# A change to a kernel

A Trainium2 kernel in raw Bass. Each change is traced through the code before it is run; then its result is given, and at the end why.

## The inputs

From the reference program:

~~~python
D_MODEL = 1024
BATCH = 1
SEQ = 512
DEPTH = 1
CHUNK = 64
EPS = 1e-6
D_MIX = D_MODEL
ATT_HEADS = 8
ATT_KV_HEADS = 2
ATT_HEAD_DIM = 64
ATT_REP = ATT_HEADS // ATT_KV_HEADS
WINDOW = 128
WIN_CHUNKS = WINDOW // CHUNK
ATT_WIDTH = ATT_HEADS * ATT_HEAD_DIM
KV_WIDTH = ATT_KV_HEADS * ATT_HEAD_DIM
SGU_WIDTH = D_MIX - ATT_WIDTH
SGU_GROUPS = 4
SGU_GROUP_DIM = SGU_WIDTH // SGU_GROUPS
SGU_LEN = 128
IN_WIDTH = ATT_WIDTH + 2 * KV_WIDTH + 2 * SGU_WIDTH
PEER_HEADS = 8
N_KEYS = 128
N_EXPERTS = N_KEYS * N_KEYS
PEER_TOPK = 16
D_KEY = 256
D_HALF = D_KEY // 2
PEER_TOKEN_BLOCK = 128
kernel_name = "hybrid_swa_sink_gmlp_peer_block"
_drawn_inputs = setup_inputs
def setup_inputs(seed: int = 0) -> dict:
    key = jax.random.key(seed)
    ks = jax.random.split(key, 20)
    D = D_MODEL
    nrm = lambda k, shape, s: jax.random.normal(k, shape, jnp.float32) * s
    gain = lambda k: 1.0 + nrm(k, (DEPTH, D), 0.05)
    return {
        "x": nrm(ks[0], (BATCH, SEQ, D), 1.0),
        "c": nrm(ks[1], (BATCH, D), 1.0),
        "w_ada": nrm(ks[2], (DEPTH, D, 6 * D), 0.5 * D ** -0.5),
        "b_ada": nrm(ks[3], (DEPTH, 6 * D), 0.01),
        "g_pre_mix": gain(ks[4]),
        "g_post_mix": gain(ks[5]),
        "g_pre_ffn": gain(ks[6]),
        "g_post_ffn": gain(ks[7]),
        "w_in": nrm(ks[8], (DEPTH, D, IN_WIDTH), D ** -0.5),
        "attn_sinks": nrm(ks[9], (DEPTH, ATT_HEADS), 1.0),
        "sgu_norm": 1.0 + nrm(ks[10], (DEPTH, SGU_WIDTH), 0.05),
        "sgu_w": nrm(ks[11], (DEPTH, SGU_GROUPS, SGU_LEN, SGU_LEN), SGU_LEN ** -0.5),
        "sgu_b": 1.0 + nrm(ks[12], (DEPTH, SGU_GROUPS, SGU_LEN), 0.1),
        "w_out": nrm(ks[13], (DEPTH, D_MIX, D), D_MIX ** -0.5),
        "peer_query": nrm(ks[14], (DEPTH, D, PEER_HEADS * D_KEY), D ** -0.5),
        "peer_keys": nrm(ks[15], (DEPTH, PEER_HEADS, 2, N_KEYS, D_HALF), D_HALF ** -0.5),
        "peer_down": nrm(ks[16], (DEPTH, N_EXPERTS, D), D ** -0.5),
        "peer_up": nrm(ks[17], (DEPTH, N_EXPERTS, D), D ** -0.5),
    }
def setup_inputs(seed=0):
    import zlib
    import numpy as np
    out = dict(_drawn_inputs(seed))
    spreads = {}
    factors = {'g_post_ffn': 4.136, 'attn_sinks': 4.288}
    for name, (base, spread) in spreads.items():
        noise = np.random.default_rng([zlib.crc32(name.encode()), seed]).standard_normal(out[name].shape)
        drawn = base * np.exp(spread * noise) if base else spread * noise
        out[name] = __import__('jax').numpy.asarray(drawn.astype(out[name].dtype))
    for name, factor in factors.items():
        out[name] = (out[name] * factor).astype(out[name].dtype)
    return out
~~~

## The kernel

This version passes the check below. Parts that the changes do not touch are left out, as marked.

~~~python
from contextlib import ExitStack
import concourse.bass as bass
from concourse import mybir
F32 = mybir.dt.float32
F32R = mybir.dt.float32r
U32 = mybir.dt.uint32
ALU = mybir.AluOpType
ACT = mybir.ActivationFunctionType
AXX = mybir.AxisListType.X
P = 128
D = 1024
T = 512
KT = D // P
NB = T // P
HEADS, KV_HEADS, HD = 8, 2, 64
CHUNK = 64
ATT = HEADS * HD
KVW = KV_HEADS * HD
SGU = D - ATT
GROUPS = SGU // P
IN_W = ATT + 2 * KVW + 2 * SGU
K_AT, V_AT = ATT, ATT + KVW
U_AT, SV_AT = ATT + 2 * KVW, ATT + 2 * KVW + SGU
PH = 8
TOPK = 16
KEYS = 128
TILES = KEYS
EPS = 1e-6
LOWEST = -3.0e38
ADA_COLUMN_A = [2, 3, 0, 1]
ADA_ROW_1 = [4, 5]
ADA_COLUMN_B = [8, 9, 6, 7]
ADA_ROW_2 = [10, 11]
ADA_ORDER = ADA_COLUMN_A + ADA_ROW_1 + ADA_COLUMN_B + ADA_ROW_2
ADA_SLOTS = 3
SH1, SC1, SH2, SC2 = 0, 8, 24, 32
ROW_C, ROW_B, ROW_G1, ROW_G2, ROWS = 0, 8, 56, 64, 72
Z_SV, Z_U, Z_K, Z_Q, Z_V, Z_VS, Z_JOBS = 0, 4, 8, 9, 13, 14, 15
Z_BANKS = [5, 6, 7, 1, 2, 3, 4]
HEAD_STEPS = 3 * 20 + 5
TB = 8
GROUP = 2
class Chain:
    def __init__(self, eng, sem):
        self.eng, self.sem, self.base, self.n = eng, sem, 0, 0
    def mark(self, ins):
        ins.then_inc(self.sem, 1)
        self.n += 1
    def wait(self):
        self.eng.wait_ge(self.sem, self.base + self.n)
    def link(self, ins):
        self.mark(ins)
        self.wait()
    def enter(self, turn, per_turn):
        self.before, self.per_turn = self.base + self.n, per_turn
        self.base, self.n = turn * per_turn + self.before, 0
    def leave(self, turns):
        assert self.n == self.per_turn, self.n
        self.base, self.n = self.before + turns * self.per_turn, 0
class Region:
    def __init__(self, nc, start, limit):
        self.nc, self.at, self.limit = nc, start, limit
# ... lines 63 to 70 left out
def build_block(nc, x, c, w_ada, b_ada, g_pre_mix, g_post_mix, g_pre_ffn, g_post_ffn, w_in, attn_sinks,
                sgu_norm, sgu_w, sgu_b, w_out, peer_query, peer_keys, peer_down, peer_up, out):
    ctx = ExitStack()
    with ctx:
        def sem(name):
            return ctx.enter_context(nc.semaphore(name))
        base, limit = -(-nc.sbuf_base // 32) * 32, nc.sbuf_usable_end
        kept = Region(nc, base, limit)
        ident = kept("ident", [P])
# ... lines 80 to 86 left out
        svsum = kept("svsum", [NB])
        x1 = kept("x1", [NB, D])
        gg2 = kept("gg2", [D])
        h2_at = kept.at
        h2hi = kept("h2hi", [KT, T], F32R)
        h2lo = kept("h2lo", [KT, T], F32R)
        rest_at = kept.at
# ... lines 94 to 102 left out
        HTW = CHUNK + T
# ... lines 104 to 112 left out
        wT = r("wT", [GROUPS, P])
        c_col = r("c_col", [KT])
        c_bc = r("c_bc", [KT, P])
        sgub = r("sgub", [GROUPS, P])
        sgun = r("sgun", [SGU])
        sinks = r("sinks", [HEADS])
        amax = r("amax", [HEADS])
        asum = r("asum", [HEADS])
        asink = r("asink", [HEADS])
        rows = r("rows", [P])
        sgw = r("sgw", [GROUPS, P])
        ajunk = sgw[:].rearrange("p g i -> p (g i)")
        r = Region(nc, hT_at, w_in_at)
        s_sb = [r(f"s_sb{i}", [HEADS, P]) for i in range(2)]
        pT = [r(f"pT{i}", [HEADS, P]) for i in range(2)]
        r = Region(nc, w_in_at, ada_at)
# ... lines 129 to 131 left out
        xn2 = r("xn2", [NB, D])
# ... lines 133 to 139 left out
        htmp = [r(f"htmp{i}", [T]) for i in range(2)]
# ... lines 141 to 152 left out
        best = r("best", [NB, PH, TOPK])
        bsum = r("bsum", [NB, PH])
        pick = r("pick", [3, NB, PH, TOPK])
        r = Region(nc, rest_at, w_in_at)
        pickT = r("pickT", [3, T])
        onehot2 = [r(f"onehot2_{i}", [TB, KEYS]) for i in range(2)]
        gated1 = [r(f"gated1_{i}", [TB, KEYS]) for i in range(2)]
        r = Region(nc, r.at, limit)
        stage = [r(f"stage{i}", [KEYS, P]) for i in range(2)]
        r = Region(nc, rest_at, limit)
        y = r("y", [NB, D])
        down = [r(f"down{i}", [D]) for i in range(2)]
        up = [r(f"up{i}", [D]) for i in range(2)]
        gate = [r(f"gate{i}", [T]) for i in range(2)]
        dhi = [r(f"dhi{i}", [KT, P], F32R) for i in range(2)]
        dlo = [r(f"dlo{i}", [KT, P], F32R) for i in range(2)]
        uhi = [[r(f"uhi{g}{i}", [D], F32R) for i in range(GROUP)] for g in range(2)]
        ulo = [[r(f"ulo{g}{i}", [D], F32R) for i in range(GROUP)] for g in range(2)]
        gel = [r(f"gel{i}", [T]) for i in range(2)]
        acts = [r(f"acts{i}", [T]) for i in range(2)]
        ahi = [[r(f"ahi{g}{i}", [T], F32R) for i in range(GROUP)] for g in range(2)]
        alo = [[r(f"alo{g}{i}", [T], F32R) for i in range(GROUP)] for g in range(2)]
        junk = r("junk", [D])
        bank = [ctx.enter_context(nc.psum_tensor(f"bank{i}", [P, 512], F32)) for i in range(8)]
        gates_dram = nc.dram_tensor("gates_dram", [TILES, KEYS, T], F32).ap()
        x_v = x[0].rearrange("(b p) d -> b p d", p=P)
        out_v = out[0].rearrange("(b p) d -> b p d", p=P)
        ada_v = w_ada[0].rearrange("(k p) n -> p k n", p=P)
# ... lines 181 to 186 left out
        def row(ap):
            return ap.broadcast_to([P] + list(ap.shape[1:]))
        def one(view, n):
            return view[bass.ds(n, 1)].rearrange("o p m -> (o p) m")
# ... lines 191 to 195 left out
        stored = [sem(f"stored{i}") for i in range(2)]
        down_in = [sem(f"down_in{i}") for i in range(2)]
        up_in = [sem(f"up_in{i}") for i in range(2)]
        gate_in = [sem(f"gate_in{i}") for i in range(2)]
        out_done = sem("out_done")
        ident_ok, zeros_ok = sem("ident_ok"), sem("zeros_ok")
        pe_rows, pe_wT, ada_used, pe_h1, pe_z = (sem(n) for n in ("pe_rows", "pe_wT", "ada_used", "pe_h1", "pe_z"))
        pe_s, pe_pt, pe_o, pe_sgu, pe_mix = (sem(n) for n in ("pe_s", "pe_pt", "pe_o", "pe_sgu", "pe_mix"))
        pe_keys, pe_h2, pe_q, pe_sc, pe_pick = (sem(n) for n in ("pe_keys", "pe_h2", "pe_q", "pe_sc", "pe_pick"))
        pe_g, pe_t, pe_d, pe_u = (sem(n) for n in ("pe_g", "pe_t", "pe_d", "pe_u"))
        act_silu, act_ss, act_root, act_h1, act_z, act_sv = (
            sem(n) for n in ("act_silu", "act_ss", "act_root", "act_h1", "act_z", "act_sv"))
        act_s, act_exp, act_pt, act_o = (sem(n) for n in ("act_s", "act_exp", "act_pt", "act_o"))
        act_keys, act_h2, act_wq, act_q, act_sc, act_gexp, act_pick, act_g = (
            sem(n) for n in ("act_keys", "act_h2", "act_wq", "act_q", "act_sc", "act_gexp", "act_pick", "act_g"))
        act_dhi, act_uhi, act_gelu, act_ahi = (sem(n) for n in ("act_dhi", "act_uhi", "act_gelu", "act_ahi"))
        dve = sem("dve")
        dve_c, dve_ms, dve_xn1, dve_mod, dve_h1, dve_wT = (
            sem(n) for n in ("dve_c", "dve_ms", "dve_xn1", "dve_mod", "dve_h1", "dve_wT"))
        dve_center, dve_vn, dve_sgu, dve_sub, dve_p, dve_gg = (
            sem(n) for n in ("dve_center", "dve_vn", "dve_sgu", "dve_sub", "dve_p", "dve_gg"))
        dve_mix, dve_x1, dve_xn2, dve_htmp, dve_h2 = (
            sem(n) for n in ("dve_mix", "dve_x1", "dve_xn2", "dve_htmp", "dve_h2"))
        dve_top, dve_pair, dve_sel, dve_bsub, dve_pick, dve_hot = (
            sem(n) for n in ("dve_top", "dve_pair", "dve_sel", "dve_bsub", "dve_pick", "dve_hot"))
        dve_dlo, dve_act, dve_alo, dve_y = (sem(n) for n in ("dve_dlo", "dve_act", "dve_alo", "dve_y"))
        pool_wq, pool_hit, pool_ulo, pool = (sem(n) for n in ("pool_wq", "pool_hit", "pool_ulo", "pool"))
        block = ctx.enter_context(nc.Block())
        @block.sync
        def _(sp):
# ... lines 226 to 257 left out
            def load_wq(h, s):
                sp.dma_start(wq[s][:], wq_v[:, :, bass.ds(h * 256 + s * P, P)]).then_inc(wq_in[s], 16)
# ... lines 260 to 263 left out
                    sp.wait_ge(act_wq, 2 * h - 1 + s)
                    sp.wait_ge(pool_wq, 2 * h - 1 + s)
                    load_wq(h, s)
            for b in range(NB):
                sp.wait_ge(act_g, (b + 1) * (P // 4))
                sp.dma_start(gates_dram[:, :, b * P:(b + 1) * P].rearrange("i p t -> p i t"),
                             stage[b % 2][:]).then_inc(stored[b % 2], 16)
            for s in range(2):
                sp.wait_ge(stored[s], 16 * NB // 2)
            def load_tile(n, s):
                sp.dma_start(down[s][:], one(down_v, n)).then_inc(down_in[s], 16)
                sp.dma_start(up[s][:], one(up_v, n)).then_inc(up_in[s], 16)
                sp.dma_start(gate[s][:], one(gates_dram, n)).then_inc(gate_in[s], 16)
# ... lines 277 to 292 left out
        def _(gp):
            gp.memset(ident[:], 0.0).then_inc(pool, 1)
            gp.iota(iota[:], pattern=[[1, P]], base=0, channel_multiplier=0,
                    allow_small_or_imprecise_dtypes=True).then_inc(ident_ok, 1)
            gp.wait_ge(pool, 1)
            gp.affine_select(out=ident[:], in_=ident[:], compare_op=ALU.not_equal, fill=1.0, base=0,
                             pattern=[[-1, P]], channel_multiplier=1).then_inc(ident_ok, 1)
            gp.wait_ge(ident_ok, 2)
            gp.memset(hT[:, :, 0:CHUNK], 0.0).then_inc(zeros_ok, 1)
            gp.wait_ge(zeros_ok, 1)
            gp.memset(kT[:, 0:CHUNK], 0.0).then_inc(zeros_ok, 1)
            gp.wait_ge(zeros_ok, 2)
            gp.memset(wT[CHUNK:P, :, 0:CHUNK], 0.0).then_inc(zeros_ok, 1)
            def split_wq(h):
                for s in range(2):
                    gp.wait_ge(act_wq, 2 * h + s + 1)
                    gp.tensor_tensor(wqlo[s][:], wq[s][:], wqhi[s][:].bitcast(F32), ALU.subtract).then_inc(pool_wq, 1)
            def weigh_hits(h):
                gp.wait_ge(dve_pair, 2 * h + 2)
                for s in range(2):
                    gp.tensor_tensor(hit[s][:], hit[s][:],
                                     topf[:, s].unsqueeze(2).broadcast_to([P, NB, TOPK, TOPK]),
                                     ALU.mult).then_inc(pool_hit, 1)
            split_wq(0)
            with gp.Fori(1, PH) as h:
                split_wq(h)
                weigh_hits(h - 1)
            weigh_hits(PH - 1)
            gp.wait_ge(stored[0], 16 * NB // 2)
            gp.wait_ge(stored[1], 16 * NB // 2)
            def split_up(i, g):
                for s in range(2):
                    n = 2 * i + s
                    gp.wait_ge(act_uhi, n + 1)
                    gp.tensor_tensor(ulo[g][s][:], up[s][:], uhi[g][s][:].bitcast(F32), ALU.subtract).then_inc(pool_ulo, 1)
            with gp.Fori(0, TILES // (2 * GROUP)) as i:
                for g in range(2):
                    split_up(2 * i + g, g)
        @block.scalar
        def _(act):
            act.dma_start(sgw[:], sgu_w[0].rearrange("g i j -> i g j")).then_inc(misc_in, 16)
# ... lines 334 to 419 left out
            for j in range(KT):
                act.wait_ge(dve_htmp, j + 1)
                act.activation(h2hi[:, j, :], htmp[j % 2][:], ACT.Copy).then_inc(act_h2, 1)
            def head(h, first=False):
                for s in range(2):
                    act.wait_ge(wq_in[s], 16 * h + 16)
                    if not first:
                        act.wait_ge(pe_q, 2 * h)
                    act.activation(wqhi[s][:], wq[s][:], ACT.Copy).then_inc(act_wq, 1)
                for s in range(2):
                    act.wait_ge(pe_q, 2 * h + s + 1)
                    if not first:
                        act.wait_ge(pe_sc, 2 * h)
                    act.activation(pqT[s][:], bank[1 + s][:], ACT.Copy).then_inc(act_q, 1)
                for s in range(2):
                    act.wait_ge(pe_sc, 2 * h + s + 1)
                    if not first:
                        act.wait_ge(dve_top, h)
                    act.activation(score[s][:].rearrange("p b k -> p (b k)"), bank[3 + s][:],
                                   ACT.Copy).then_inc(act_sc, 1)
# ... lines 440 to 444 left out
                           pick[:, 2].rearrange("p b h k -> p (b h k)"), ACT.Exp).then_inc(act_gexp, 1)
            for k in range(3):
                act.wait_ge(pe_pick, k + 1)
                act.activation(pickT[:, k, :], bank[5 + k][:], ACT.Copy).then_inc(act_pick, 1)
            for b in range(NB):
                if b >= 2:
                    act.wait_ge(stored[b % 2], 16)
                with act.Fori(0, P // (2 * TB)) as i:
# ... lines 453 to 457 left out
                                bank[1 + 2 * u + s][:].rearrange("p (t i) -> p t i", t=4),
                                ACT.Copy).then_inc(act_g, 1)
            for s in range(2):
                act.wait_ge(stored[s], 16 * NB // 2)
            def down_hi(n, s):
                for k in range(2):
                    act.wait_ge(pe_t, 2 * n + k + 1)
                    act.activation(dhi[s][:, 4 * k:4 * k + 4, :].rearrange("p k e -> p (k e)"), bank[k][:],
                                   ACT.Copy).then_inc(act_dhi, 1)
            def tile(i, g, s, first=False, second=False, last=False):
                n = 2 * i + s
                if not last:
                    down_hi(n + 1, 1 - s)
                if not first and not second:
                    act.wait_ge(pe_u, 8 * (i - 1))
                act.wait_ge(up_in[s], 16 * i + 16)
                act.activation(uhi[g][s][:], up[s][:], ACT.Copy).then_inc(act_uhi, 1)
                act.wait_ge(pe_d, n + 1)
                if not first:
                    act.wait_ge(dve_act, n - 1)
                act.activation(gel[s][:], bank[2 + s][:], ACT.Gelu).then_inc(act_gelu, 1)
                act.wait_ge(dve_act, n + 1)
                act.activation(ahi[g][s][:], acts[s][:], ACT.Copy).then_inc(act_ahi, 1)
            down_hi(0, 0)
            for g in range(2):
                for s in range(2):
                    tile(g, g, s, first=g == 0, second=g == 1)
            with act.Fori(1, TILES // 4 - 1) as i:
                for g in range(2):
                    for s in range(2):
                        tile(2 * i + g, g, s)
            for g in range(2):
                for s in range(2):
                    tile(TILES // 2 - 2 + g, g, s, last=g == 1 and s == 1)
            for b in range(NB):
                act.wait_ge(dve_y, 8 * (TILES // 2))
                act.activation(junk[:], y[:, b, :], ACT.Square, accum_out=ssq[:, 24 + b:25 + b]).then_inc(act_ss, 1)
                act.wait_ge(act_ss, NB + 3 * NB + b + 1)
            act.wait_ge(dve_ms, 3 + 2 * NB)
            act.activation(root[:, 16:20], ssq[:, 24:28], ACT.Sqrt).then_inc(act_root, 1)
        @block.vector
        def _(ve):
            ch = Chain(ve, dve)
            def mean_square(dst, src, width):
                return ve.tensor_scalar(dst, src, 1.0 / width, EPS, ALU.mult, ALU.add)
# ... lines 503 to 615 left out
            for j in range(KT + 1):
                if j < KT:
                    ve.wait_ge(pe_h2, j + 1)
                    if j >= 2:
                        ve.wait_ge(dve_h2, j - 1)
                    ve.tensor_scalar(htmp[j % 2][:], bank[1 + j % 4][:], scale2[:, j:j + 1],
                                     modc[:, SH2 + j:SH2 + j + 1], ALU.mult, ALU.add).then_inc(dve_htmp, 1)
                if j >= 1:
                    ve.wait_ge(act_h2, j)
# ... lines 625 to 687 left out
            ch.link(ve.reciprocal(bsum[:], bsum[:]))
            ve.tensor_tensor(pick[:, 2], best[:], bsum[:].unsqueeze(3).broadcast_to([P, NB, PH, TOPK]),
                             ALU.mult).then_inc(dve_pick, 1)
            ve.wait_ge(act_pick, 3)
            def hot_rows(m, u):
                tokens = bass.ds(m * TB, TB)
                ve.tensor_tensor(onehot2[u][:], iota[:].unsqueeze(1).broadcast_to([P, TB, KEYS]),
                                 pickT[:, 1, tokens].unsqueeze(2).broadcast_to([P, TB, KEYS]), ALU.is_equal).then_inc(dve_hot, 1)
                for k in range(TB):
                    ve.tensor_scalar(gated1[u][:, k, :], iota[:], pickT[:, 0, bass.ds(m * TB + k, 1)],
                                     pickT[:, 2, bass.ds(m * TB + k, 1)], ALU.is_equal, ALU.mult).then_inc(dve_hot, 1)
            for u in range(2):
                hot_rows(u, u)
            with ve.Fori(1, T // (2 * TB)) as i:
                for u in range(2):
                    ve.wait_ge(pe_g, 4 * i + 2 * u - 2)
                    hot_rows(2 * i + u, u)
            for s in range(2):
                ve.wait_ge(stored[s], 16 * NB // 2)
            ch.link(ve.memset(y[:], 0.0))
            def down_lo(n, s):
                if n is not None:
                    ve.wait_ge(pe_d, n - 1)
                for k in range(2):
                    ve.wait_ge(act_dhi, 2 * (0 if n is None else n) + k + 1)
                    part = slice(4 * k, 4 * k + 4)
                    ve.tensor_tensor(dlo[s][:, part, :].rearrange("p k e -> p (k e)"), bank[k][:],
                                     dhi[s][:, part, :].rearrange("p k e -> p (k e)").bitcast(F32),
                                     ALU.subtract).then_inc(dve_dlo, 1)
            def add_y(i, q):
                ve.wait_ge(pe_u, 8 * i + q + 1)
                part = y[:, q // 2, (q % 2) * 512:(q % 2) * 512 + 512]
                ve.tensor_tensor(part, part, bank[4 + q % 4][:], ALU.add).then_inc(dve_y, 1)
            def tile(i, g, s, first=False, last=False):
                n = 2 * i + s
                if not last:
                    down_lo(n + 1, 1 - s)
                if not first:
                    for q in range(4 * s, 4 * s + 4):
                        add_y(i - 1, q)
                ve.wait_ge(act_gelu, n + 1)
                ve.wait_ge(gate_in[s], 16 * i + 16)
                if not first:
                    ve.wait_ge(dve_alo, n - 1)
                ve.tensor_tensor(acts[s][:], gel[s][:], gate[s][:], ALU.mult).then_inc(dve_act, 1)
                ve.wait_ge(act_ahi, n + 1)
                ve.tensor_tensor(alo[g][s][:], acts[s][:], ahi[g][s][:].bitcast(F32), ALU.subtract).then_inc(dve_alo, 1)
            down_lo(None, 0)
            for g in range(2):
                for s in range(2):
                    tile(g, g, s, first=g == 0)
            with ve.Fori(1, TILES // 4 - 1) as i:
                for g in range(2):
                    for s in range(2):
                        tile(2 * i + g, g, s)
            for g in range(2):
                for s in range(2):
                    tile(TILES // 2 - 2 + g, g, s, last=g == 1 and s == 1)
            for q in range(8):
                add_y(TILES // 2 - 1, q)
            ve.wait_ge(act_ss, NB + 3 * NB + NB)
            mean_square(ssq[:, 24:28], ssq[:, 24:28], D).then_inc(dve_ms, 1)
            ve.wait_ge(act_root, 2 + 2 * NB + 1)
# ... lines 751 to 757 left out
        def _(pe):
# ... lines 759 to 900 left out
                    last = pe.transpose(bank[5 + m % 2][:, k * P:(k + 1) * P], keys[:, 4 * m + k, :], ident[:])
                last.then_inc(pe_keys, 1)
            pe.wait_ge(dve_xn2, NB)
            for j in range(KT):
                if j >= 4:
                    pe.wait_ge(dve_htmp, j - 3)
                for b in range(NB):
                    last = pe.transpose(bank[1 + j % 4][:, b * P:(b + 1) * P], xn2[:, b, j * P:(j + 1) * P], ident[:])
                last.then_inc(pe_h2, 1)
            pe.wait_ge(act_h2, KT)
            pe.wait_ge(dve_h2, KT)
            pe.wait_ge(act_keys, 4)
            def head(h, first=False):
                for s in range(2):
                    pe.wait_ge(act_wq, 2 * h + s + 1)
                    pe.wait_ge(pool_wq, 2 * h + s + 1)
                    for k in range(KT):
                        pe.matmul(bank[1 + s][:], wqhi[s][:, k, :], h2hi[:, k, :], start=k == 0, stop=False)
                        pe.matmul(bank[1 + s][:], wqhi[s][:, k, :], h2lo[:, k, :], start=False, stop=False)
                        last = pe.matmul(bank[1 + s][:], wqlo[s][:, k, :], h2hi[:, k, :], start=False, stop=k == KT - 1)
                    last.then_inc(pe_q, 1)
                for s in range(2):
                    pe.wait_ge(act_q, 2 * h + s + 1)
                    if not first:
                        pe.wait_ge(act_sc, 2 * h)
                    for b in range(NB):
                        last = pe.matmul(bank[3 + s][:, b * P:(b + 1) * P], pqT[s][:, b * P:(b + 1) * P],
                                         keysT[:, bass.ds(2 * h + s, 1), :].rearrange("p o k -> p (o k)"),
                                         start=True, stop=True)
                    last.then_inc(pe_sc, 1)
# ... lines 931 to 933 left out
            pe.wait_ge(dve_pick, 1)
            pe.wait_ge(dve_sel, 2 * PH)
            for k in range(3):
                for b in range(NB):
                    last = pe.transpose(bank[5 + k][:, b * P:(b + 1) * P], pick[:, k, b].rearrange("p h k -> p (h k)"), ident[:])
                last.then_inc(pe_pick, 1)
            def gate_products(m, u, first=False):
                pe.wait_ge(dve_hot, 9 * m + 9)
                for s in range(2):
                    if not first:
                        pe.wait_ge(act_g, 2 * m + s - 3)
                    for k in range(4):
                        last = pe.matmul(bank[1 + 2 * u + s][:, k * P:(k + 1) * P], onehot2[u][:, 4 * s + k, :],
                                         gated1[u][:, 4 * s + k, :], start=True, stop=True)
                    last.then_inc(pe_g, 1)
            for u in range(2):
                gate_products(u, u, first=True)
            with pe.Fori(1, T // (2 * TB)) as i:
                for u in range(2):
                    gate_products(2 * i + u, u)
            def transpose_down(n, s, first=False):
                pe.wait_ge(down_in[s], 8 * (n - s) + 16)
                for k in range(2):
                    if not first:
                        pe.wait_ge(dve_dlo, 2 * n + k - 1)
                    for q in range(4):
                        at = (4 * k + q) * P
                        last = pe.transpose(bank[k][:, q * P:(q + 1) * P], down[s][:, at:at + P], ident[:])
                    last.then_inc(pe_t, 1)
            def multiply_down(n, s, first=False):
                pe.wait_ge(dve_dlo, 2 * n + 2)
                if not first:
                    pe.wait_ge(act_gelu, n - 1)
                for k in range(KT):
                    pe.matmul(bank[2 + s][:], dhi[s][:, k, :], h2hi[:, k, :], start=k == 0, stop=False)
                    pe.matmul(bank[2 + s][:], dhi[s][:, k, :], h2lo[:, k, :], start=False, stop=False)
                    last = pe.matmul(bank[2 + s][:], dlo[s][:, k, :], h2hi[:, k, :], start=False, stop=k == KT - 1)
                last.then_inc(pe_d, 1)
            def multiply_up(i, g, q, first=False):
                if q < 4 and not first:
                    pe.wait_ge(dve_y, 8 * i + q - 3)
                elif q >= 4:
                    pe.wait_ge(dve_y, 8 * i + q - 3)
                rows_, half = slice((q // 2) * P, (q // 2 + 1) * P), slice((q % 2) * 512, (q % 2) * 512 + 512)
                for s in range(GROUP):
                    pe.matmul(bank[4 + q % 4][:], ahi[g][s][:, rows_], uhi[g][s][:, half], start=s == 0, stop=False)
                    pe.matmul(bank[4 + q % 4][:], ahi[g][s][:, rows_], ulo[g][s][:, half], start=False, stop=False)
                    last = pe.matmul(bank[4 + q % 4][:], alo[g][s][:, rows_], uhi[g][s][:, half],
                                     start=False, stop=s == GROUP - 1)
                last.then_inc(pe_u, 1)
            def group_ready(i):
                pe.wait_ge(dve_alo, 2 * i + 2)
                pe.wait_ge(pool_ulo, 2 * i + 2)
            def tile(i, g, s, first=False, second=False, last=False):
                n = 2 * i + s
                if not last:
                    transpose_down(n + 1, 1 - s)
                multiply_down(n, s, first=first)
                if not first:
                    if s == 0:
                        group_ready(i - 1)
                    for q in range(4 * s, 4 * s + 4):
                        multiply_up(i - 1, 1 - g, q, first=second)
            transpose_down(0, 0, first=True)
            for g in range(2):
# ... lines 999 to 1005 left out
                for s in range(2):
                    tile(TILES // 2 - 2 + g, g, s, last=g == 1 and s == 1)
            group_ready(TILES // 2 - 1)
            for q in range(8):
                multiply_up(TILES // 2 - 1, 1, q)
_INS = ["x", "c", "w_ada", "b_ada", "g_pre_mix", "g_post_mix", "g_pre_ffn", "g_post_ffn", "w_in", "attn_sinks",
        "sgu_norm", "sgu_w", "sgu_b", "w_out", "peer_query", "peer_keys", "peer_down", "peer_up"]
def kernel(**inputs):
# ... lines 1014 to 1018 left out
    args = [nc.dram_tensor(n, a.shape, mybir.dt.from_np(a.dtype), kind="ExternalInput").ap() for n, a in arrays.items()]
    result = nc.dram_tensor("out_x", arrays["in_x"].shape, F32, kind="ExternalOutput").ap()
# ... lines 1021 to 1024 left out
~~~

## The check

Each version is built for the chip and then run in the instruction-level simulator with its race detector on. The run must end, and the outputs must be finite and agree with the reference within bounds. A version can fail by a data race, a semaphore race, a deadlock, NaN or inf, wrong values, a read of memory that it has not written, or a refusal by the build. The simulator fills memory that was never written with NaN and refuses most reads of bytes that still belong to an earlier tile.

## Change 1, to the kernel above

~~~diff
--- before.py
+++ after.py
@@ -39,6 +39,10 @@
 Z_BANKS = [5, 6, 7, 1, 2, 3, 4]
 HEAD_STEPS = 3 * 20 + 5
 TB = 8
+GB = NB - 1
+TD = GB * P
+PICKS = PH * TOPK
+OUTS = 2 * GB
 GROUP = 2
 class Chain:
     def __init__(self, eng, sem):
@@ -87,6 +91,11 @@
         svsum = kept("svsum", [NB])
         x1 = kept("x1", [NB, D])
         gg2 = kept("gg2", [D])
+        h2nat_at = kept.at
+        h2nat = kept("h2nat", [D])
+        ids_at = kept.at
+        ids = kept("ids", [PICKS], U32)
+        gate3 = kept("gate3", [PICKS])
         h2_at = kept.at
         h2hi = kept("h2hi", [KT, T], F32R)
         h2lo = kept("h2lo", [KT, T], F32R)
@@ -113,8 +122,6 @@
         wT = r("wT", [GROUPS, P])
         c_col = r("c_col", [KT])
         c_bc = r("c_bc", [KT, P])
-        sgub = r("sgub", [GROUPS, P])
-        sgun = r("sgun", [SGU])
         sinks = r("sinks", [HEADS])
         amax = r("amax", [HEADS])
         asum = r("asum", [HEADS])
@@ -122,6 +129,9 @@
         rows = r("rows", [P])
         sgw = r("sgw", [GROUPS, P])
         ajunk = sgw[:].rearrange("p g i -> p (g i)")
+        r = Region(nc, h2nat_at, ids_at)
+        sgub = r("sgub", [GROUPS, P])
+        sgun = r("sgun", [SGU])
         r = Region(nc, hT_at, w_in_at)
         s_sb = [r(f"s_sb{i}", [HEADS, P]) for i in range(2)]
         pT = [r(f"pT{i}", [HEADS, P]) for i in range(2)]
@@ -154,7 +164,7 @@
         bsum = r("bsum", [NB, PH])
         pick = r("pick", [3, NB, PH, TOPK])
         r = Region(nc, rest_at, w_in_at)
-        pickT = r("pickT", [3, T])
+        pickT = r("pickT", [3, TD])
         onehot2 = [r(f"onehot2_{i}", [TB, KEYS]) for i in range(2)]
         gated1 = [r(f"gated1_{i}", [TB, KEYS]) for i in range(2)]
         r = Region(nc, r.at, limit)
@@ -163,18 +173,24 @@
         y = r("y", [NB, D])
         down = [r(f"down{i}", [D]) for i in range(2)]
         up = [r(f"up{i}", [D]) for i in range(2)]
-        gate = [r(f"gate{i}", [T]) for i in range(2)]
+        gate = [r(f"gate{i}", [TD]) for i in range(2)]
         dhi = [r(f"dhi{i}", [KT, P], F32R) for i in range(2)]
         dlo = [r(f"dlo{i}", [KT, P], F32R) for i in range(2)]
         uhi = [[r(f"uhi{g}{i}", [D], F32R) for i in range(GROUP)] for g in range(2)]
         ulo = [[r(f"ulo{g}{i}", [D], F32R) for i in range(GROUP)] for g in range(2)]
-        gel = [r(f"gel{i}", [T]) for i in range(2)]
-        acts = [r(f"acts{i}", [T]) for i in range(2)]
-        ahi = [[r(f"ahi{g}{i}", [T], F32R) for i in range(GROUP)] for g in range(2)]
-        alo = [[r(f"alo{g}{i}", [T], F32R) for i in range(GROUP)] for g in range(2)]
+        gel = [r(f"gel{i}", [TD]) for i in range(2)]
+        acts = [r(f"acts{i}", [TD]) for i in range(2)]
+        ahi = [[r(f"ahi{g}{i}", [TD], F32R) for i in range(GROUP)] for g in range(2)]
+        alo = [[r(f"alo{g}{i}", [TD], F32R) for i in range(GROUP)] for g in range(2)]
         junk = r("junk", [D])
+        rows_d = [r(f"rows_d{i}", [D]) for i in range(4)]
+        rows_u = [r(f"rows_u{i}", [D]) for i in range(4)]
+        idx = [r(f"idx{i}", [1], U32) for i in range(4)]
+        dots = r("dots", [4])
+        gel3 = r("gel3", [4])
+        coef = r("coef", [4])
         bank = [ctx.enter_context(nc.psum_tensor(f"bank{i}", [P, 512], F32)) for i in range(8)]
-        gates_dram = nc.dram_tensor("gates_dram", [TILES, KEYS, T], F32).ap()
+        gates_dram = nc.dram_tensor("gates_dram", [TILES, KEYS, TD], F32).ap()
         x_v = x[0].rearrange("(b p) d -> b p d", p=P)
         out_v = out[0].rearrange("(b p) d -> b p d", p=P)
         ada_v = w_ada[0].rearrange("(k p) n -> p k n", p=P)
@@ -197,18 +213,21 @@
         down_in = [sem(f"down_in{i}") for i in range(2)]
         up_in = [sem(f"up_in{i}") for i in range(2)]
         gate_in = [sem(f"gate_in{i}") for i in range(2)]
+        rows_d_in = [sem(f"rows_d_in{i}") for i in range(4)]
+        rows_u_in = [sem(f"rows_u_in{i}") for i in range(4)]
         out_done = sem("out_done")
         ident_ok, zeros_ok = sem("ident_ok"), sem("zeros_ok")
         pe_rows, pe_wT, ada_used, pe_h1, pe_z = (sem(n) for n in ("pe_rows", "pe_wT", "ada_used", "pe_h1", "pe_z"))
         pe_s, pe_pt, pe_o, pe_sgu, pe_mix = (sem(n) for n in ("pe_s", "pe_pt", "pe_o", "pe_sgu", "pe_mix"))
         pe_keys, pe_h2, pe_q, pe_sc, pe_pick = (sem(n) for n in ("pe_keys", "pe_h2", "pe_q", "pe_sc", "pe_pick"))
-        pe_g, pe_t, pe_d, pe_u = (sem(n) for n in ("pe_g", "pe_t", "pe_d", "pe_u"))
+        pe_g, pe_t, pe_d, pe_u, pe_hn = (sem(n) for n in ("pe_g", "pe_t", "pe_d", "pe_u", "pe_hn"))
         act_silu, act_ss, act_root, act_h1, act_z, act_sv = (
             sem(n) for n in ("act_silu", "act_ss", "act_root", "act_h1", "act_z", "act_sv"))
         act_s, act_exp, act_pt, act_o = (sem(n) for n in ("act_s", "act_exp", "act_pt", "act_o"))
         act_keys, act_h2, act_wq, act_q, act_sc, act_gexp, act_pick, act_g = (
             sem(n) for n in ("act_keys", "act_h2", "act_wq", "act_q", "act_sc", "act_gexp", "act_pick", "act_g"))
-        act_dhi, act_uhi, act_gelu, act_ahi = (sem(n) for n in ("act_dhi", "act_uhi", "act_gelu", "act_ahi"))
+        act_dhi, act_uhi, act_gelu, act_ahi, act_hn, act_g3 = (
+            sem(n) for n in ("act_dhi", "act_uhi", "act_gelu", "act_ahi", "act_hn", "act_g3"))
         dve = sem("dve")
         dve_c, dve_ms, dve_xn1, dve_mod, dve_h1, dve_wT = (
             sem(n) for n in ("dve_c", "dve_ms", "dve_xn1", "dve_mod", "dve_h1", "dve_wT"))
@@ -219,7 +238,10 @@
         dve_top, dve_pair, dve_sel, dve_bsub, dve_pick, dve_hot = (
             sem(n) for n in ("dve_top", "dve_pair", "dve_sel", "dve_bsub", "dve_pick", "dve_hot"))
         dve_dlo, dve_act, dve_alo, dve_y = (sem(n) for n in ("dve_dlo", "dve_act", "dve_alo", "dve_y"))
-        pool_wq, pool_hit, pool_ulo, pool = (sem(n) for n in ("pool_wq", "pool_hit", "pool_ulo", "pool"))
+        dve_ids, dve_dot, dve_coef, dve_add = (sem(n) for n in ("dve_ids", "dve_dot", "dve_coef", "dve_add"))
+        pool_wq, pool_hit, pool_ulo, pool_idx, pool_sent, pool = (
+            sem(n) for n in ("pool_wq", "pool_hit", "pool_ulo", "pool_idx", "pool_sent", "pool"))
+        STORED = [16 * len(range(s, GB, 2)) for s in range(2)]
         block = ctx.enter_context(nc.Block())
         @block.sync
         def _(sp):
@@ -264,12 +286,12 @@
                     sp.wait_ge(act_wq, 2 * h - 1 + s)
                     sp.wait_ge(pool_wq, 2 * h - 1 + s)
                     load_wq(h, s)
-            for b in range(NB):
+            for b in range(GB):
                 sp.wait_ge(act_g, (b + 1) * (P // 4))
                 sp.dma_start(gates_dram[:, :, b * P:(b + 1) * P].rearrange("i p t -> p i t"),
                              stage[b % 2][:]).then_inc(stored[b % 2], 16)
             for s in range(2):
-                sp.wait_ge(stored[s], 16 * NB // 2)
+                sp.wait_ge(stored[s], STORED[s])
             def load_tile(n, s):
                 sp.dma_start(down[s][:], one(down_v, n)).then_inc(down_in[s], 16)
                 sp.dma_start(up[s][:], one(up_v, n)).then_inc(up_in[s], 16)
@@ -318,16 +340,37 @@
                 split_wq(h)
                 weigh_hits(h - 1)
             weigh_hits(PH - 1)
-            gp.wait_ge(stored[0], 16 * NB // 2)
-            gp.wait_ge(stored[1], 16 * NB // 2)
-            def split_up(i, g):
-                for s in range(2):
-                    n = 2 * i + s
+            gp.wait_ge(stored[0], STORED[0])
+            gp.wait_ge(stored[1], STORED[1])
+            gp.wait_ge(dve_ids, 1)
+            def gather(rows_, table, k):
+                return gp.indirect_dma_start(rows_[k][:], None, table[0], bass.IndirectOffsetOnAxis(ap=idx[k][:, 0:1], axis=0),
+                                             engine_sem=pool_sent)
+            def gather_up(n, k, first=False):
+                if not first:
+                    gp.wait_ge(dve_add, n - 7)
+                gather(rows_u, peer_up, k).then_inc(rows_u_in[k], 16)
+            def turn(i, first=False, second=False):
+                for k in range(4):
+                    n = 4 * i + k
+                    if not first:
+                        gather_up(n, k, first=second)
+                        gp.wait_ge(pool_sent, sent(n))
+                        gp.wait_ge(dve_dot, n - 3)
+                    gp.tensor_copy(idx[k][:], ids[:, bass.ds(n, 1)]).then_inc(pool_idx, 1)
+                    gp.wait_ge(pool_idx, n + 1)
+                    gather(rows_d, peer_down, k).then_inc(rows_d_in[k], 16)
                     gp.wait_ge(act_uhi, n + 1)
+                    g, s = k // 2, k % 2
                     gp.tensor_tensor(ulo[g][s][:], up[s][:], uhi[g][s][:].bitcast(F32), ALU.subtract).then_inc(pool_ulo, 1)
-            with gp.Fori(0, TILES // (2 * GROUP)) as i:
-                for g in range(2):
-                    split_up(2 * i + g, g)
+            def sent(n):
+                return 2 * (n - 4) + 5
+            turn(0, first=True)
+            turn(1, second=True)
+            with gp.Fori(2, PICKS // 4) as i:
+                turn(i)
+            for k in range(4):
+                gather_up(PICKS + k, k)
         @block.scalar
         def _(act):
             act.dma_start(sgw[:], sgu_w[0].rearrange("g i j -> i g j")).then_inc(misc_in, 16)
@@ -420,6 +463,9 @@
             for j in range(KT):
                 act.wait_ge(dve_htmp, j + 1)
                 act.activation(h2hi[:, j, :], htmp[j % 2][:], ACT.Copy).then_inc(act_h2, 1)
+            for s in range(2):
+                act.wait_ge(pe_hn, 4 * s + 4)
+                act.activation(h2nat[:, s * 512:s * 512 + 512], bank[7 * s][:], ACT.Copy).then_inc(act_hn, 1)
             def head(h, first=False):
                 for s in range(2):
                     act.wait_ge(wq_in[s], 16 * h + 16)
@@ -445,8 +491,8 @@
                            pick[:, 2].rearrange("p b h k -> p (b h k)"), ACT.Exp).then_inc(act_gexp, 1)
             for k in range(3):
                 act.wait_ge(pe_pick, k + 1)
-                act.activation(pickT[:, k, :], bank[5 + k][:], ACT.Copy).then_inc(act_pick, 1)
-            for b in range(NB):
+                act.activation(pickT[:, k, :], bank[5 + k][:, 0:TD], ACT.Copy).then_inc(act_pick, 1)
+            for b in range(GB):
                 if b >= 2:
                     act.wait_ge(stored[b % 2], 16)
                 with act.Fori(0, P // (2 * TB)) as i:
@@ -458,7 +504,7 @@
                                 bank[1 + 2 * u + s][:].rearrange("p (t i) -> p t i", t=4),
                                 ACT.Copy).then_inc(act_g, 1)
             for s in range(2):
-                act.wait_ge(stored[s], 16 * NB // 2)
+                act.wait_ge(stored[s], STORED[s])
             def down_hi(n, s):
                 for k in range(2):
                     act.wait_ge(pe_t, 2 * n + k + 1)
@@ -469,15 +515,18 @@
                 if not last:
                     down_hi(n + 1, 1 - s)
                 if not first and not second:
-                    act.wait_ge(pe_u, 8 * (i - 1))
+                    act.wait_ge(pe_u, OUTS * (i - 1))
                 act.wait_ge(up_in[s], 16 * i + 16)
                 act.activation(uhi[g][s][:], up[s][:], ACT.Copy).then_inc(act_uhi, 1)
                 act.wait_ge(pe_d, n + 1)
                 if not first:
                     act.wait_ge(dve_act, n - 1)
-                act.activation(gel[s][:], bank[2 + s][:], ACT.Gelu).then_inc(act_gelu, 1)
+                act.activation(gel[s][:], bank[2 + s][:, 0:TD], ACT.Gelu).then_inc(act_gelu, 1)
                 act.wait_ge(dve_act, n + 1)
                 act.activation(ahi[g][s][:], acts[s][:], ACT.Copy).then_inc(act_ahi, 1)
+            def gelu_dots(i):
+                act.wait_ge(dve_dot, 4 * i)
+                act.activation(gel3[:], dots[:], ACT.Gelu).then_inc(act_g3, 1)
             down_hi(0, 0)
             for g in range(2):
                 for s in range(2):
@@ -486,11 +535,16 @@
                 for g in range(2):
                     for s in range(2):
                         tile(2 * i + g, g, s)
+                        if g == 0 and s == 0:
+                            gelu_dots(i)
             for g in range(2):
                 for s in range(2):
                     tile(TILES // 2 - 2 + g, g, s, last=g == 1 and s == 1)
+                    if g == 0 and s == 0:
+                        gelu_dots(TILES // 4 - 1)
+            gelu_dots(TILES // 4)
             for b in range(NB):
-                act.wait_ge(dve_y, 8 * (TILES // 2))
+                act.wait_ge(dve_y, OUTS * (TILES // 2)) if b < GB else act.wait_ge(dve_add, PICKS)
                 act.activation(junk[:], y[:, b, :], ACT.Square, accum_out=ssq[:, 24 + b:25 + b]).then_inc(act_ss, 1)
                 act.wait_ge(act_ss, NB + 3 * NB + b + 1)
             act.wait_ge(dve_ms, 3 + 2 * NB)
@@ -618,6 +672,7 @@
                     ve.wait_ge(pe_h2, j + 1)
                     if j >= 2:
                         ve.wait_ge(dve_h2, j - 1)
+                        ve.wait_ge(pe_hn, j - 1)
                     ve.tensor_scalar(htmp[j % 2][:], bank[1 + j % 4][:], scale2[:, j:j + 1],
                                      modc[:, SH2 + j:SH2 + j + 1], ALU.mult, ALU.add).then_inc(dve_htmp, 1)
                 if j >= 1:
@@ -688,6 +743,13 @@
             ch.link(ve.reciprocal(bsum[:], bsum[:]))
             ve.tensor_tensor(pick[:, 2], best[:], bsum[:].unsqueeze(3).broadcast_to([P, NB, PH, TOPK]),
                              ALU.mult).then_inc(dve_pick, 1)
+            ve.wait_ge(dve_pick, 1)
+            number = best[:, GB].rearrange("p h k -> p (h k)")
+            ch.mark(ve.tensor_copy(gate3[:], pick[:, 2, GB].rearrange("p h k -> p (h k)")))
+            ch.link(ve.scalar_tensor_tensor(out=number, in0=pick[:, 0, GB].rearrange("p h k -> p (h k)"),
+                                            scalar=float(KEYS), in1=pick[:, 1, GB].rearrange("p h k -> p (h k)"),
+                                            op0=ALU.mult, op1=ALU.add))
+            ve.tensor_copy(ids[:], number).then_inc(dve_ids, 1)
             ve.wait_ge(act_pick, 3)
             def hot_rows(m, u):
                 tokens = bass.ds(m * TB, TB)
@@ -698,12 +760,12 @@
                                      pickT[:, 2, bass.ds(m * TB + k, 1)], ALU.is_equal, ALU.mult).then_inc(dve_hot, 1)
             for u in range(2):
                 hot_rows(u, u)
-            with ve.Fori(1, T // (2 * TB)) as i:
+            with ve.Fori(1, TD // (2 * TB)) as i:
                 for u in range(2):
                     ve.wait_ge(pe_g, 4 * i + 2 * u - 2)
                     hot_rows(2 * i + u, u)
             for s in range(2):
-                ve.wait_ge(stored[s], 16 * NB // 2)
+                ve.wait_ge(stored[s], STORED[s])
             ch.link(ve.memset(y[:], 0.0))
             def down_lo(n, s):
                 if n is not None:
@@ -714,17 +776,34 @@
                     ve.tensor_tensor(dlo[s][:, part, :].rearrange("p k e -> p (k e)"), bank[k][:],
                                      dhi[s][:, part, :].rearrange("p k e -> p (k e)").bitcast(F32),
                                      ALU.subtract).then_inc(dve_dlo, 1)
-            def add_y(i, q):
-                ve.wait_ge(pe_u, 8 * i + q + 1)
+            def add_y(i, g, q):
+                ve.wait_ge(pe_u, OUTS * i + q + 1)
                 part = y[:, q // 2, (q % 2) * 512:(q % 2) * 512 + 512]
-                ve.tensor_tensor(part, part, bank[4 + q % 4][:], ALU.add).then_inc(dve_y, 1)
-            def tile(i, g, s, first=False, last=False):
-                n = 2 * i + s
+                ve.tensor_tensor(part, part, bank[4 + (OUTS * g + q) % 4][:], ALU.add).then_inc(dve_y, 1)
+            def dot(n, k, turn):
+                ve.wait_ge(rows_d_in[k], 4 * (n - k) + 16)
+                if k or turn is not None:
+                    ve.wait_ge(dve_dot, n)
+                if turn is not None:
+                    ve.wait_ge(act_g3, turn)
+                ve.scalar_tensor_tensor(out=junk[:], in0=rows_d[k][:], scalar=1.0, in1=h2nat[:], op0=ALU.mult,
+                                        op1=ALU.mult, accum_out=dots[:, k:k + 1]).then_inc(dve_dot, 1)
+            def coefficients(i):
+                ve.wait_ge(act_g3, i)
+                ve.tensor_tensor(coef[:], gel3[:], gate3[:, bass.ds(4 * (i - 1), 4)], ALU.mult).then_inc(dve_coef, 1)
+                ve.wait_ge(dve_coef, i)
+            def add_up(n, k):
+                ve.wait_ge(rows_u_in[k], 4 * (n - k) + 16)
+                ve.scalar_tensor_tensor(out=y[:, GB, :], in0=rows_u[k][:], scalar=coef[:, k:k + 1], in1=y[:, GB, :],
+                                        op0=ALU.mult, op1=ALU.add).then_inc(dve_add, 1)
+                ve.wait_ge(dve_add, n + 1)
+            def tile(i, g, s, turn, first=False, last=False):
+                n, k = 2 * i + s, 2 * g + s
                 if not last:
                     down_lo(n + 1, 1 - s)
                 if not first:
-                    for q in range(4 * s, 4 * s + 4):
-                        add_y(i - 1, q)
+                    for q in range(3 * s, 3 * s + 3):
+                        add_y(i - 1, 1 - g, q)
                 ve.wait_ge(act_gelu, n + 1)
                 ve.wait_ge(gate_in[s], 16 * i + 16)
                 if not first:
@@ -732,19 +811,27 @@
                 ve.tensor_tensor(acts[s][:], gel[s][:], gate[s][:], ALU.mult).then_inc(dve_act, 1)
                 ve.wait_ge(act_ahi, n + 1)
                 ve.tensor_tensor(alo[g][s][:], acts[s][:], ahi[g][s][:].bitcast(F32), ALU.subtract).then_inc(dve_alo, 1)
+                if turn is not None and k == 0:
+                    coefficients(turn)
+                if turn is not None:
+                    add_up(n - 4, k)
+                dot(n, k, turn)
             down_lo(None, 0)
             for g in range(2):
                 for s in range(2):
-                    tile(g, g, s, first=g == 0)
+                    tile(g, g, s, None, first=g == 0)
             with ve.Fori(1, TILES // 4 - 1) as i:
                 for g in range(2):
                     for s in range(2):
-                        tile(2 * i + g, g, s)
+                        tile(2 * i + g, g, s, i)
             for g in range(2):
                 for s in range(2):
-                    tile(TILES // 2 - 2 + g, g, s, last=g == 1 and s == 1)
-            for q in range(8):
-                add_y(TILES // 2 - 1, q)
+                    tile(TILES // 2 - 2 + g, g, s, TILES // 4 - 1, last=g == 1 and s == 1)
+            coefficients(TILES // 4)
+            for q in range(OUTS):
+                add_y(TILES // 2 - 1, 1, q)
+                if q < 4:
+                    add_up(PICKS - 4 + q, q)
             ve.wait_ge(act_ss, NB + 3 * NB + NB)
             mean_square(ssq[:, 24:28], ssq[:, 24:28], D).then_inc(dve_ms, 1)
             ve.wait_ge(act_root, 2 + 2 * NB + 1)
@@ -901,12 +988,20 @@
                     last = pe.transpose(bank[5 + m % 2][:, k * P:(k + 1) * P], keys[:, 4 * m + k, :], ident[:])
                 last.then_inc(pe_keys, 1)
             pe.wait_ge(dve_xn2, NB)
-            for j in range(KT):
-                if j >= 4:
-                    pe.wait_ge(dve_htmp, j - 3)
-                for b in range(NB):
-                    last = pe.transpose(bank[1 + j % 4][:, b * P:(b + 1) * P], xn2[:, b, j * P:(j + 1) * P], ident[:])
-                last.then_inc(pe_h2, 1)
+            for j in range(KT + 1):
+                if j < KT:
+                    if j >= 4:
+                        pe.wait_ge(dve_htmp, j - 3)
+                    for b in range(NB):
+                        last = pe.transpose(bank[1 + j % 4][:, b * P:(b + 1) * P], xn2[:, b, j * P:(j + 1) * P], ident[:])
+                    last.then_inc(pe_h2, 1)
+                if j >= 1:
+                    k = j - 1
+                    pe.wait_ge(dve_htmp, k + 1)
+                    if k == 4:
+                        pe.wait_ge(dve_gg, 4)
+                    pe.transpose(bank[7 * (k // 4)][:, (k % 4) * P:(k % 4 + 1) * P], htmp[k % 2][:, GB * P:T],
+                                 ident[:]).then_inc(pe_hn, 1)
             pe.wait_ge(act_h2, KT)
             pe.wait_ge(dve_h2, KT)
             pe.wait_ge(act_keys, 4)
@@ -934,7 +1029,7 @@
             pe.wait_ge(dve_pick, 1)
             pe.wait_ge(dve_sel, 2 * PH)
             for k in range(3):
-                for b in range(NB):
+                for b in range(GB):
                     last = pe.transpose(bank[5 + k][:, b * P:(b + 1) * P], pick[:, k, b].rearrange("p h k -> p (h k)"), ident[:])
                 last.then_inc(pe_pick, 1)
             def gate_products(m, u, first=False):
@@ -948,7 +1043,7 @@
                     last.then_inc(pe_g, 1)
             for u in range(2):
                 gate_products(u, u, first=True)
-            with pe.Fori(1, T // (2 * TB)) as i:
+            with pe.Fori(1, TD // (2 * TB)) as i:
                 for u in range(2):
                     gate_products(2 * i + u, u)
             def transpose_down(n, s, first=False):
@@ -965,21 +1060,19 @@
                 if not first:
                     pe.wait_ge(act_gelu, n - 1)
                 for k in range(KT):
-                    pe.matmul(bank[2 + s][:], dhi[s][:, k, :], h2hi[:, k, :], start=k == 0, stop=False)
-                    pe.matmul(bank[2 + s][:], dhi[s][:, k, :], h2lo[:, k, :], start=False, stop=False)
-                    last = pe.matmul(bank[2 + s][:], dlo[s][:, k, :], h2hi[:, k, :], start=False, stop=k == KT - 1)
+                    pe.matmul(bank[2 + s][:, 0:TD], dhi[s][:, k, :], h2hi[:, k, 0:TD], start=k == 0, stop=False)
+                    pe.matmul(bank[2 + s][:, 0:TD], dhi[s][:, k, :], h2lo[:, k, 0:TD], start=False, stop=False)
+                    last = pe.matmul(bank[2 + s][:, 0:TD], dlo[s][:, k, :], h2hi[:, k, 0:TD], start=False, stop=k == KT - 1)
                 last.then_inc(pe_d, 1)
             def multiply_up(i, g, q, first=False):
-                if q < 4 and not first:
-                    pe.wait_ge(dve_y, 8 * i + q - 3)
-                elif q >= 4:
-                    pe.wait_ge(dve_y, 8 * i + q - 3)
-                rows_, half = slice((q // 2) * P, (q // 2 + 1) * P), slice((q % 2) * 512, (q % 2) * 512 + 512)
+                if q >= 4 or not first:
+                    pe.wait_ge(dve_y, OUTS * i + q - 3)
+                got = bank[4 + (OUTS * g + q) % 4]
+                tokens, half = slice((q // 2) * P, (q // 2 + 1) * P), slice((q % 2) * 512, (q % 2) * 512 + 512)
                 for s in range(GROUP):
-                    pe.matmul(bank[4 + q % 4][:], ahi[g][s][:, rows_], uhi[g][s][:, half], start=s == 0, stop=False)
-                    pe.matmul(bank[4 + q % 4][:], ahi[g][s][:, rows_], ulo[g][s][:, half], start=False, stop=False)
-                    last = pe.matmul(bank[4 + q % 4][:], alo[g][s][:, rows_], uhi[g][s][:, half],
-                                     start=False, stop=s == GROUP - 1)
+                    pe.matmul(got[:], ahi[g][s][:, tokens], uhi[g][s][:, half], start=s == 0, stop=False)
+                    pe.matmul(got[:], ahi[g][s][:, tokens], ulo[g][s][:, half], start=False, stop=False)
+                    last = pe.matmul(got[:], alo[g][s][:, tokens], uhi[g][s][:, half], start=False, stop=s == GROUP - 1)
                 last.then_inc(pe_u, 1)
             def group_ready(i):
                 pe.wait_ge(dve_alo, 2 * i + 2)
@@ -992,7 +1085,7 @@
                 if not first:
                     if s == 0:
                         group_ready(i - 1)
-                    for q in range(4 * s, 4 * s + 4):
+                    for q in range(3 * s, 3 * s + 3):
                         multiply_up(i - 1, 1 - g, q, first=second)
             transpose_down(0, 0, first=True)
             for g in range(2):
@@ -1006,7 +1099,7 @@
                 for s in range(2):
                     tile(TILES // 2 - 2 + g, g, s, last=g == 1 and s == 1)
             group_ready(TILES // 2 - 1)
-            for q in range(8):
+            for q in range(OUTS):
                 multiply_up(TILES // 2 - 1, 1, q)
 _INS = ["x", "c", "w_ada", "b_ada", "g_pre_mix", "g_post_mix", "g_pre_ffn", "g_post_ffn", "w_in", "attn_sinks",
         "sgu_norm", "sgu_w", "sgu_b", "w_out", "peer_query", "peer_keys", "peer_down", "peer_up"]
~~~

### Trace

1. Hunks in order.
- Constants: GB = 3, TD = 384, PICKS = 128, OUTS = 6.
- New kept tensors h2nat, ids (U32), gate3; sgub and sgun move onto h2nat's bytes.
- pickT, gate, gel, acts, ahi, alo, gates_dram shrink to TD; new rows_d, rows_u, idx, dots, gel3, coef.
- New semaphores; STORED = [32, 16].
- SP: three gate stores.
- Pool: split_up becomes turn, with indirect gathers, idx copies, pool_idx, pool_sent.
- ACT: h2nat copied from bank 0 and bank 7; TD slices; gelu_dots; final waits on dve_y and dve_add.
- DVE: wait on pe_hn; gate3, number, ids; add_y bank rotation; dot, coefficients, add_up.
- PE: htmp transposes into bank 0 and 7; three pick blocks; TD matmuls; three multiply_up per tile.

2. Stores. b = 0, 2 raise stored[0] to 32 and b = 1 raises stored[1] to 16, as STORED says. act_g: 24 turns × 4 = 96 = 3 × 32, the last SP wait. Lines 277 to 292 (SP tile loop) are left out.

3. Space. New: h2nat 4096 + ids 512 + gate3 512 kept, rows 8 × 4096 = 32768. Saved: 14 tensors × 512 = 7168 in the last region, 4096 for sgub and sgun. The total cannot be formed, since Region and several tensors are left out. sgub 2048 + sgun 2048 = 4096 fits h2nat exactly.

4. h2nat. Who last reads sgub and sgun? The spatial stage, left out; PE's `pe.wait_ge(dve_xn2, NB)` precedes pe_hn, and ACT writes h2nat after `pe_hn >= 4`. Is htmp overwritten under PE? DVE trip j = 2 waits `pe_hn >= 1`, the transpose of htmp[0] at k = 0; j = 7 waits 6, k = 5. Cycle test: PE trip j = 1 raises pe_h2 to 2, then waits dve_htmp ≥ 1, given by DVE j = 0. No cycle. Bank 7 is guarded by `dve_gg >= 4`; the increments of dve_gg and the earlier users of bank 0 are left out. Later writers of bank 7 (pick, k = 2, then `multiply_up`) follow act_wq, which ACT raises after the h2nat copies in its queue.

5. ids and gate3. `ve.wait_ge(dve_pick, 1)` orders the read of pick[:, 2] and the overwrite of best[:, 3]; `ch.link` waits for both gate3 and number; values stay at or below 127 × 128 + 127 = 16383. These come after select, outside the head loop. gate3 is a kept copy, so later aliasing of pick does not reach it. Pool waits `dve_ids >= 1`.

6. Bank rotation. PE group i, slot g = i mod 2, output q uses bank 4 + (6g + q) % 4, equal to (6i + q) % 4 because 12 is a multiple of 4. Output m = 6i + q waits dve_y ≥ m − 3, so add m − 4 on the same bank is done. i = 0: q = 0..3 unguarded, q = 4 waits 1. Last: i = 63, q = 5 waits 380 of 384. ACT's `pe_u >= OUTS * (i - 1)` at i = 2 is 6, all of group 0. These agree.

7. Pool's gathers by number. Turn 0 issues four down gathers, sends 1 to 4. For n ≥ 4 the up gather is send 4 + 2(n − 4) + 1 = sent(n): n = 4 gives 5, n = 5 gives 7, n = 127 gives 251. It reads idx[k] holding pick n − 4, and the wait precedes the idx overwrite. What engine_sem marks exactly, the Trainium skill does not say. At the wait no later send has been issued, so only the intended increments meet it.
rows_d[k] reuse: `dve_dot >= n - 3` means dot n − 4 is done. rows_u[k] reuse: the gather at n ≥ 8 overwrites pick n − 8; `dve_add >= n - 7` covers add n − 8. Tail: n = 128 waits 121, n = 131 waits 124. Counts: dot n = 5, k = 1 waits rows_d_in[1] ≥ 32, second gather; add_up(127, 3) waits 512, the 32nd up gather. One gather per semaphore is in flight.

8. Deadlock test. DVE tile n runs add_up(n − 4), needing Pool step n's up gather, which needs add n − 8 from tile n − 4. Pool step n − 1 must pass `act_uhi >= n`, raised in ACT tile n − 1 after pe_u ≥ 6(i − 1). group_ready(i − 1) needs pool_ulo ≥ 2i, steps up to 2i − 1, which need only DVE tiles four back. gelu_dots(i) follows ACT tile 4i and waits dve_dot ≥ 4i, given in DVE tile 4i − 1; coefficients(i) in DVE tile 4i waits act_g3 ≥ i. Nothing waits forward. In the tail act_g3 reaches 32 and dve_add 128.

9. dots, gel3, coef. dot of turn i overwrites dots after `act_g3 >= turn`. Does gelu_dots(i + 1) overwrite gel3 under coefficients(i)? It waits dve_dot ≥ 4i + 4, and dot 4i + 3 follows `dve_coef >= i`. coef is rewritten after `dve_add >= n + 1`. y[:, 3] is zeroed by the linked memset. All closed.

10. junk. It had one writer, ACT's Square; dot now writes it on DVE. Between dots: `dve_dot >= n`. First ACT write, b = 0, waits dve_y ≥ 384. That increment sits on the last add_y. Is dot 127's completion known by then? Directly after dot 127 comes coefficients(32), waiting act_g3 ≥ 32, which follows ACT's own `dve_dot >= 128` in gelu_dots(32). ACT therefore waited for dot 127 itself, and the write-after-write is ordered.

11. First read of h2nat. act_hn is incremented and no printed line waits on it. Is the ACT write still ordered before dot 0? DVE waits act_pick ≥ 3 and many later ACT increments attached to instructions behind the copy. The Trainium skill (PSUM — Partial Sum Buffer) states that the ScalarE queue is strict FIFO and that attached increments fire on completion; it states in-order completion only for matmuls. The order thus rests on later ACT completions implying the earlier copy, hundreds of instructions back. The same reliance guards PE's reuse of bank 0 and bank 7. This is likely, not proven by a line.

12. Operands. PE transposes fp32 htmp[:, 384:512] into a 128-column bank slice. The gathers issue from Pool, as the Trainium skill (DMA: Bandwidth & Descriptors) requires for indirect DMA, with row index below 16384. The idx copy is U32 to U32 on SBUF. ACT's final Square for b < 3 reads y[:, b] while add_up touches y[:, 3] only, and all adds precede add_y q = 5 anyway.

13. Weighing. No printed line gives a certain fault. Counts, ring reuse and bank rotation agree. Remaining risks, in order: a race report on h2nat or bank 0/7 for the unwaited act_hn, the idx[k] overwrite closed only by `gp.wait_ge(pool_sent, sent(n))`, and space. The riskiest new access is that idx overwrite, and that wait closes it. The forecast is a pass, with a data race next.

Verdict before the run: it passes the check (chance of passing: 57 in 100).

### Result

The version failed with a data race.

~~~text
RaceCondition: Single-core race (core 0)
WRITE(idx0_172) without proper synchronization with prior op READ(idx0_172) that updates rows_u_in0 to 16, but this WRITE only waited on rows_u_in0 >= 0.
Prior Instruction I-419 :  PL DMACopy out=[dt.float32@rows_u0_168_set:[[1024, 128], [1, 1024]]] in=[dt.float32@in_peer_up_set:[[1024, 16384], [1, 1024]], dt.uint32@idx0_172_set:[[1, 128], [1, 1]], R[Pool_last_index_417]] queue=qPoolDynamic mode=Copy oob_is_err=True cce_op=AluOpType.bypass single_packet=False ant_dge_precooked=False  update:S[rows_u_in0]+=16 update:S[pool_sent]++1
Current Instruction I-422 :  PL TensorCopy wait:S[dve_dot]>=1 out=[dt.uint32@idx0_172_set:[[1, 128], [1, 1]]] in=[dt.uint32@ids_61_set+4:[[128, 128], [1, 1]]]  update:S[pool_idx]++1
~~~

## Trying a fix

The message names Pool's up gather I-419, which reads idx0 and raises rows_u_in0 to 16, and the copy I-422 for n = 4, which overwrites idx0 from ids + 4. The copy is ordered after `dve_dot` >= 1, but after nothing of rows_u_in0: its count is 0. The new line `gp.wait_ge(pool_sent, sent(n))` waits only for pool_sent, 5 at n = 4. By the message, that increment does not release the DMA's read of idx0. Step 7 took it as closing the reuse. The earlier down gather is covered, because dot n - 4 waited for rows_d_in. One repair is to wait for the up gather's completion before the copy. In turn i, slot k has issued i up gathers, so rows_u_in[k] must reach 16 * i. The one line serves all four slots and both kinds of turn.

~~~diff
--- before.py
+++ after.py
@@ -356,5 +356,5 @@
                     if not first:
                         gather_up(n, k, first=second)
-                        gp.wait_ge(pool_sent, sent(n))
+                        gp.wait_ge(rows_u_in[k], 16 * i)
                         gp.wait_ge(dve_dot, n - 3)
                     gp.tensor_copy(idx[k][:], ids[:, bass.ds(n, 1)]).then_inc(pool_idx, 1)
@@ -364,6 +364,4 @@
                     g, s = k // 2, k % 2
                     gp.tensor_tensor(ulo[g][s][:], up[s][:], uhi[g][s][:].bitcast(F32), ALU.subtract).then_inc(pool_ulo, 1)
-            def sent(n):
-                return 2 * (n - 4) + 5
             turn(0, first=True)
             turn(1, second=True)
~~~

At n = 4 the copy now waits rows_u_in[0] >= 16, and in turn 31 each slot waits 496, its 31st up gather. Each awaited gather is already issued, so the wait adds no cycle, and the next increment of the same semaphore comes later in Pool's order. No space changes. The message's `dve_dot` >= 1 suggests that dot 0 read h2nat without a report. Later turns, the tail and left-out lines could still hide a fault. A pass is likelier. Chance of passing: 80 in 100.

The patched version passed the check.

The pass confirms that waiting for the up gather's completion removes the reported race, and that no further fault shows. The patched version was not run on a chip. The patch cures the fault that the check reported, by adding a real wait and not by hiding the access. Pool gives up the overlap of each up gather with the index copy and down gather that follow it. `engine_sem=pool_sent` stays, now with no printed wait on it. Deleting `sent` only removed unused code.

## Why change 1 failed

The deciding rule comes from the run's message: a gather's read of its index tile counts as finished once the gather's completion semaphore is reached, and the engine's own count does not stand in for that. Before the change Pool issued no indirect gathers and kept no index tile, so nothing here needed protection. Harm on a chip is not settled (not run): the runs do not show what `engine_sem` marks or when the index is last read.

The trace in hindsight. Step 7 reached the access and let it through. It said "It reads idx[k] holding pick n − 4, and the wait precedes the idx overwrite". It checked the count, sent(4) = 5, which is right, but left open what the increment marks. Step 13 nevertheless made it a finding: "that wait closes it". Its opening, "No printed line gives a certain fault", falls with it, since the gather and the copy that raced are both printed in `turn`.

The printed code showed the gap. Step 7 traced `rows_d` and `rows_u` back to waits that rest on completion semaphores, but not `idx`.

Step 13's ranking was also wrong. Its list put the unwaited `act_hn` of step 11 first and the `idx` overwrite second, although it then called that overwrite the riskiest new access; the run reported the overwrite. The patched version leaves `act_hn` as it was and passed, which settles nothing about the chip. The counts in steps 2, 6 and 7 hold on recount.

To carry over. When a change rewrites the index tile of an indirect DMA, trace a chain of waits from the overwrite back to the 16-count completion semaphore of every gather that read the old index. A wait on `engine_sem` did not satisfy the race detector here.
